# A change to a kernel

A Trainium2 kernel in raw Bass. Each change is traced through the code before it is run; then its result is given, and at the end why.

## The inputs

From the reference program:

~~~python
D_MODEL = 1024
BATCH = 1
SEQ = 512
DEPTH = 2
N_MIXERS = 2
N_A = (DEPTH + 1) // 2
N_B = DEPTH // 2
EPS = 1e-6
M_HEADS = 8
M_DV = D_MODEL // M_HEADS
M_DK = M_DV // 2
M_CHUNK = 128
GATE_CAP = 15.0
A_IN = 2 * M_HEADS * M_DK + 2 * D_MODEL + 2 * M_HEADS
G_CHUNK = 128
G_FFN = 4 * D_MODEL
G_HALF = G_FFN // 2
G_GROUP = 128
G_GROUPS = G_HALF // G_GROUP
FFN_HIDDEN = 4 * D_MODEL
DEPTH_2 = 1
Q_BLOCK = 128
H_A = 8
QK_NOPE = 128
QK_ROPE = 64
V_DIM = 128
Q_LORA = 256
KV_LORA = 128
ROPE_THETA = 10000.0
H_B = 16
KV_B = 4
GROUP = H_B // KV_B
HD_B = 64
WINDOW = 128
NUM_BUCKETS = 32
MAX_DISTANCE = 128
D_FF = 2816
CONV_W = 3
W_IN_SIZES = (Q_LORA, KV_LORA + QK_ROPE, H_B * HD_B, KV_B * HD_B, KV_B * HD_B, D_MODEL, D_MODEL)
W_IN_COLS = sum(W_IN_SIZES)
W_IN_SPLITS = tuple(int(s) for s in np.cumsum(W_IN_SIZES)[:-1])
_drawn_inputs = setup_inputs
def setup_inputs(seed=0):
    out = dict(first_inputs(seed))
    for name, value in second_inputs(seed + 1).items():
        if name != "x":
            out[name + "_2"] = value
    return out
def setup_inputs(seed=0):
    import zlib
    import numpy as np
    out = dict(_drawn_inputs(seed))
    spreads = {}
    factors = {'b_b_in': 7.853,
     'b_ln_g': 3.307,
     'b_ln_b': 8.0,
     'norm1_g_2': 5.248,
     'q_a_norm_g_2': 8.0,
     'kv_a_norm_g_2': 8.0,
     'sinks_2': 8.0,
     'conv_b_2': 19.99,
     'norm2_g_2': 7.882}
    for name, (base, spread) in spreads.items():
        noise = np.random.default_rng([zlib.crc32(name.encode()), seed]).standard_normal(out[name].shape)
        drawn = base * np.exp(spread * noise) if base else spread * noise
        out[name] = __import__('jax').numpy.asarray(drawn.astype(out[name].dtype))
    for name, factor in factors.items():
        out[name] = (out[name] * factor).astype(out[name].dtype)
    return out
~~~

## The kernel

This version passes the check below. Parts that the changes do not touch are left out, as marked.

~~~python
import math
from contextlib import ExitStack
import numpy as np
import concourse.bass as bass
from concourse import mybir
F32 = mybir.dt.float32
F32R = mybir.dt.float32r
I32 = mybir.dt.int32
ALU = mybir.AluOpType
ACT = mybir.ActivationFunctionType
AX = mybir.AxisListType.X
P = 128
S = 512
D = 1024
KB = D // P
NC = S // P
# ... lines 17 to 66 left out
def program(nc, A, out):
    ctx = ExitStack()
    with ctx:
# ... lines 70 to 75 left out
        for name, kb in (("X", 16), ("H", 32), ("G", 32), ("U", 32), ("Y", 16), ("RAW", 16), ("WHI", 16),
                         ("WLO", 16), ("AD", 8), ("T", 8), ("S2", 4), ("C", 4)):
# ... lines 78 to 89 left out
        def sem(name):
            if name not in sems:
                sems[name] = ctx.enter_context(nc.semaphore(name))
            return sems[name]
# ... lines 94 to 103 left out
        T = [at(f"tmp{i}", "T", [P, S], F32, i * 2048) for i in range(4)]
        sqa = at("sq_sum", "S2", [P, S])
        diag = at("diag", "S2", [P, S], F32, 2048)
        rs_sb = at("rs_sb", "C", [P, S])
# ... lines 108 to 111 left out
        bandm = at("t5_row_sb", "C", [WH, 512], F32, 2048)
# ... lines 113 to 115 left out
        ones = sm("ones", [P, P])
# ... lines 117 to 126 left out
        bank = [ctx.enter_context(nc.psum_tensor(f"bank{i}", [P, S], F32)) for i in range(8)]
# ... lines 128 to 139 left out
        qT = at("q_T", "G", [P, 4, S])
        kT = at("k_T", "G", [P, 4, S], F32, 8192)
        v_tok = at("v_tok", "G", [P, NC, D], F32, 16384)
# ... lines 143 to 166 left out
        s_old = mx("s_old", [P, 4, NC])
        n_bd = mx("n_bd", [P, 4, 2])
        den = mx("den", [P, 8])
# ... lines 170 to 175 left out
        C_bd = at("C_bd", "C", [P, 4, 256])
        kw = at("kw", "S2", [P, 4 * P])
# ... lines 178 to 206 left out
        cos = at("cos", "C", [P, S])
        sin = at("sin", "C", [P, S], F32, 2048)
# ... lines 209 to 216 left out
        pt = rt + [at(f"probs_t{i}", "C", [P, S], F32, i * 2048) for i in range(2)]
# ... lines 218 to 350 left out
        def _(pe):
            def evacuated(bk, q):
                pe.wait_ge(sem(f"evac{bk}"), q + 1)
            def tile(t, s, q, hi, lo, kc=KB, tok=False, ready=None):
# ... lines 355 to 357 left out
                for b in range(2):
                    evacuated(2 * s + b, q)
                    for half in range(2 if tok else 1):
                        for k in range(kc):
# ... lines 362 to 369 left out
                            else:
                                bs = slice(b * P, b * P + P)
# ... lines 372 to 376 left out
            def ada_mm(a, s):
                pe.wait_ge(sem("ada_summed"), a + 1)
                for j in range(2):
                    mm = pe.matmul(bank[4 + s][:, j:j + 1], acc[:, s, j * P:j * P + P],
                                   ones[:, 0:1], start=True, stop=True)
                mm.then_inc(sem("ada_mm"), 1)
            def stats(name, blocks, skip=lambda b: False):
                for b, sq in enumerate(blocks):
# ... lines 385 to 387 left out
                    for c in range(NC):
                        mm = pe.matmul(stat[:, c:c + 1], sq[:, c * P:c * P + P], ones[:, 0:1],
# ... lines 390 to 392 left out
            def spread(name, out=None, dg=None):
                pe.wait_ge(sem("diag_ready"), NI[name] + 1)
                pe.matmul(RS[:] if out is None else out, ones[:], (diag if dg is None else dg)[:],
                          start=True, stop=True).then_inc(sem("rs_ready"), 1)
            def sums(half, n, sq, first=True, last=True):
                pe.wait_ge(sem(f"sq_ready{half}"), n + 1)
                for c in range(2):
                    mm = pe.matmul(bank[4 * half][:, c:c + 1], sq[:, half * HALF + c * P:half * HALF + c * P + P],
                                   ones[:, 0:1], start=(first and c == 0), stop=(last and c == 1), skip_group_check=True)
# ... lines 402 to 405 left out
            def spread_half(half, n):
                pe.wait_ge(sem(f"diag_ready{half}"), n + 1)
                pe.matmul(bank[4 * half][:, 0:HALF], ones[:], diag[:, half * HALF:half * HALF + HALF],
                          start=True, stop=True).then_inc(sem(f"rs_ready{half}"), 1)
            def pair(t, q, hi, lo, ready=None, between=None):
                for half in range(2):
                    hs = slice(half * HALF, half * HALF + HALF)
                    for m in range(4):
# ... lines 414 to 418 left out
                        bs = slice(b * P, b * P + P)
# ... lines 420 to 422 left out
                            ab = [(wh[:, k, bs], hi[:, k, hs]), (wh[:, k, bs], lo[:, k, hs]), (wl[:, k, bs], hi[:, k, hs])]
                            for j, (x, y) in enumerate(ab):
                                mm = pe.matmul(bank[4 * half + m][:, hs], x, y, start=(k == 0 and j == 0),
                                               stop=(k == KB - 1 and j == 2))
                        mm.then_inc(sem("block_done" if half else "half_done"), 1)
                        if between:
                            between(half, m)
            def boundary(name, t, q, hi, lo, before_second=None):
                kb_ = BOUNDS[name]
                def between(half, m):
                    if half == 0 and m == 3 and before_second:
                        before_second()
                    if half and m == 0:
                        sums(0, 9 * kb_, sqa)
                    if half and m == 1:
                        spread_half(0, 2 * kb_)
                pair(t, q, hi, lo, between=between)
                if name != "out2":
                    x_sums(name, 0)
                sums(1, 9 * kb_, sqa)
                if name != "out2":
                    spread_half(0, 2 * kb_ + 1)
                spread_half(1, 2 * kb_)
            def second_norm(name):
                def between(half, m):
                    if half == 0 and m:
                        x_sums(name, 1, [range(2), range(2, 6), range(6, KB)][m - 1])
                    if half == 0 and m == 3:
                        spread_half(1, 2 * BOUNDS[name] + 1)
                return between
            def h_halves(name):
                return [(sem(f"h_ready{half}"), 8 * BOUNDS[name]) for half in range(2)]
            def mixer():
                bcast = lambda x: x.broadcast_to([8, P])
                pe.wait_ge(sem("gw_split"), 1)
                for c in range(NC):
                    for k in range(KB):
                        h_c, l_c = h_hi[:, k, c * P:c * P + P], h_lo[:, k, c * P:c * P + P]
                        for j, (x, y) in enumerate([(h_c, gw_hi[:, k]), (h_c, gw_lo[:, k]), (l_c, gw_hi[:, k])]):
                            mm = pe.matmul(bank[4][:, c * 16:c * 16 + 16], x, y, start=(k == j == 0),
                                           stop=(k == KB - 1 and j == 2))
                mm.then_inc(sem("gates_mm"), 1)
                for b in range(4):
                    evacuated(b, N0["a_out"] // 4)
                for c in range(NC):
                    for pair in range(4):
                        mm = pe.transpose(bank[c][:, pair * P:pair * P + P], kT[:, pair, c * P:c * P + P], ident)
                    mm.then_inc(sem("k_turned"), 1)
                pe.wait_ge(sem("gates_ready"), 1)
                for c in range(NC):
                    pe.transpose(bank[5][0:8, c * P:c * P + P], in_g[:, c], ident)
                    mm = pe.transpose(bank[6][0:8, c * P:c * P + P], log_f[:, c], ident)
                mm.then_inc(sem("gates_turned"), 1)
                pe.wait_ge(sem("nm_ready"), 1)
                for h in range(8):
                    if h < 4:
                        pe.wait_ge(sem("k_tok"), h + 1)
                    else:
                        pe.wait_ge(sem("nm_copied"), h - 3)
                    pe.matmul(bank[h % 4][:], bcast(ident[0:8, h:h + 1]), nm8[:], start=True, stop=True)\
                        .then_inc(sem("nm_mm"), 1)
                pe.wait_ge(sem("gate_funcs"), 3)
                for a, src in enumerate([s8, lf8, em8]):
                    for c in range(NC):
                        o = 64 + (a * NC + c) * 8
                        pe.transpose(bank[7][:, o:o + 8], src[:, c * P:c * P + P], ident[0:8, 0:8])
                for h in range(8):
                    r = 64 * (h % 2)
                    mm = pe.matmul(bank[7][r:r + 64, 160 + 4 * (h // 2):164 + 4 * (h // 2)],
# ... lines 492 to 501 stand in the diff
                            r = slice(64 * (h % 2), 64 * (h % 2) + 64)
# ... lines 503 to 516 stand in the diff
                            h = 2 * j + hg
                            pe.matmul(bank[4 + hg][:, j * P:j * P + P], T[hg][:, j * P:j * P + P],
                                      v_tok[:, c, h * P:h * P + P], start=True, stop=True)
# ... lines 520 to 534 stand in the diff
                            pe.wait_ge(sem("m_gated"), 2 * c + hg)
# ... lines 536 to 541 stand in the diff
            for i, rows in enumerate(ROWS):
                n = sum(k for _, k in rows)
                mm = pe.transpose(bank[4][:, c0:c0 + n], rows_sb[i][0:n, :], ident[0:n, 0:n])
                c0 += n
            mm.then_inc(sem("cols_ready"), 1)
            pe.wait_ge(sem("ones_set"), 1)
            pe.wait_ge(sem("x_in"), 16 * NC)
            for b in range(KB):
                if b >= 4:
                    pe.wait_ge(sem("x_copied"), b - 3)
                for c in range(NC):
                    mm = pe.transpose(bank[b % 4][:, c * P:c * P + P], x_tok[:, c, b * P:b * P + P], ident)
                mm.then_inc(sem("x_turned"), 1)
                if b:
                    stats("x0", [T[k % 2] for k in range(KB)], lambda k, b=b: k != b - 1)
            stats("x0", [T[k % 2] for k in range(KB)], lambda k: k != KB - 1)
            for a in range(ADA_HEAD):
                ada_mm(a, a % 2)
            spread("x0")
            def a_in(i0, tok):
                def body(i):
                    for s in range(2):
                        tile(2 * (i + i0) + s, s, i + i0, h_hi, h_lo, tok=tok,
                             ready=[(sem("h_ready"), 0)] if s == 0 and i0 == 0 else None)
                        ada_mm(ADA_HEAD + 2 * (i + i0) + s, s)
                loop(pe, 2, body)
            a_in(0, False)
            a_in(2, True)
            a_in(4, False)
            mixer()
            t0, q0 = T0["a_out"], N0["a_out"] // 4
            pe.wait_ge(sem("mix_out"), 2 * NC)
            for i in range(2):
                tile(t0 + i, i % 2, q0 + i // 2, h_hi, h_lo, ready=None)
                ada_mm(20 + i, i % 2)
            pe.wait_ge(sem("t5_in"), 48)
            pe.matmul(bank[6][0:WH, :], relb[:], onehot[:], start=True, stop=True).then_inc(sem("t5_mm"), 1)
            def last_ada():
                for i in range(2, 4):
                    ada_mm(20 + i, i % 2)
                pe.wait_ge(sem("ada_added"), 1)
            boundary("a_out", t0 + 2, q0 + 1, h_hi, h_lo, before_second=last_ada)
            def ffn(name, first, ada):
                t0, q0 = T0[name], N0[name] // 4
                def group(g, ada=ada, last=False, after=None):
                    if after:
                        pair(t0, q0, h_hi, h_lo, after, second_norm(after))
                    for j in range(2 if after else 0, 6 if last else 8):
                        up = j < 4
                        ready = None
                        if j == 4:
                            ready = [(sem("ffn_g"), G0[name] + 4 + 8 * g)]
                        tile(t0 + 8 * g + j, j % 2, q0 + 4 * g + j // 2, h_hi if up else g_hi, h_lo if up else g_lo,
                             ready=ready)
                        if ada and (not last or j < 2):
                            ada_mm(22 + 8 * g + j, j % 2)
                group(0, after=first)
                with pe.Fori(1, 3) as g:
                    group(g)
                group(3, last=True)
                boundary(name, t0 + 30, q0 + 15, g_hi, g_lo)
            ffn("ffn0", "a_out", True)
            t0, q0 = T0["b_in"], N0["b_in"] // 4
            norm = second_norm("ffn0")
            for half in range(2):
                for s in range(2):
                    m = 2 * s + half
                    if half == 0:
                        pe.wait_ge(sem("split_done"), t0 + s + 1)
                    evacuated(m, q0)
# ... lines 612 to 653 left out
            pair(t0, q0, h_hi, h_lo, "ffn1", second_norm("ffn1"))
# ... lines 655 to 663 left out
            for c in range(NC):
                mm = pe.matmul(bank[4][:, c:c + 1], T[2][:, c * P:c * P + P], ones[:, 0:1], start=(c == 0),
# ... lines 666 to 704 left out
            def la_scores(u):
# ... lines 706 to 708 left out
                r = slice(64 * (h % 2), 64 * (h % 2) + 64)
                cs = slice(c * P, c * P + P)
                pe.matmul(bank[4 + u % 4][:], qn[:, h, cs], kn[:, h, :], start=True, stop=False)
                pe.matmul(bank[4 + u % 4][:], qr[r, h // 2, cs], krope[r, 0, :], start=False, stop=True)\
# ... lines 713 to 739 left out
            def wa_scores(u):
# ... lines 741 to 744 left out
                r = slice(64 * (h % 2), 64 * (h % 2) + 64)
# ... lines 746 to 798 left out
        def _(act):
# ... lines 800 to 816 left out
            def y_square(m, y, hs=slice(0, S)):
# ... lines 818 to 823 left out
            def boundary(name, u, q, y, shift):
                kb_ = BOUNDS[name]
                two = name != "out2"
                hs = [slice(half * HALF, half * HALF + HALF) for half in range(2)]
# ... lines 828 to 862 left out
                    rs_out(1, 2 * kb_)
                    hi(0, range(KB))
                    x_squares(1, range(KB))
                    rs_out(1, 2 * kb_ + 1)
                else:
                    hi(0, range(4))
                    y_square(2, y[2], hs[1])
                    hi(0, range(4, KB))
                    y_square(3, y[3], hs[1])
                    step_end(u, 1, q)
                    rs_out(1, 2 * kb_)
                hi(1, range(KB))
            act.wait_ge(sem("cols_copied"), 1)
            act.activation(c_act[:], col("c", 0, KB), ACT.Silu).then_inc(sem("c_act"), 1)
            for b in range(KB):
                act.wait_ge(sem("x_turned"), b + 1)
                act.activation(X[:, b], bank[b % 4][:], ACT.Copy).then_inc(sem("x_copied"), 1)
                act.wait_ge(sem("x_copied"), b + 1)
                if b >= 2:
                    act.wait_ge(sem("sq_used"), b - 1)
                else:
                    act.wait_ge(sem("cols_ready"), 1)
                act.activation(T[b % 2][:], X[:, b], ACT.Square).then_inc(sem("sq_ready"), 1)
            for s in range(2):
                act.wait_ge(sem(f"tile_in{s}"), 16)
                act.activation(w_hi[s][:], raw[s][:], ACT.Copy).then_inc(sem("hi_done"), 1)
            ada_in(ADA_HEAD, 0, ADA_HEAD)
            h_split(0)
            def a_in(i, kind, i0):
                for s in range(2):
                    q = i + i0
                    for b in range(2):
                        done(s, b, q)
                        src = bank[2 * s + b]
                        m = 2 * s + b
                        if kind == "q":
                            x = act.activation(qT[:, m], src[:], ACT.Copy)
                        elif kind == "k":
                            x = act.activation(kT[:, m], src[:], ACT.Copy, scale=DK ** -0.5)
                        elif kind == "v":
                            x = act.activation(v_tok[:, 2 * b:2 * b + 2, bass.ds((2 * i + s) * 256, 256)],
                                               src[:].rearrange("p (c n) -> p c n", c=2), ACT.Copy)
                        else:
                            x = act.activation(gate_o[:, bass.ds(4 * i + m, 1), :].rearrange("p a n -> p (a n)"),
                                               src[:], ACT.Sigmoid)
                        x.then_inc(sem(f"evac{2 * s + b}"), 1)
                    step_end(q, s, q)
                    ada_in(9 + 2 * q + s, 0, 9 + 2 * q + s)
            a_in(0, "q", 0)
            a_in(0, "k", 1)
            loop(act, 2, lambda i: a_in(i, "v", 2))
            loop(act, 2, lambda i: a_in(i, "o", 4))
            act.wait_ge(sem("gates_in"), 32)
            act.activation(gw_hi[:], gw_raw[:], ACT.Copy).then_inc(sem("gw_hi"), 1)
            for c in range(NC):
                act.wait_ge(sem("k_turned"), c + 1)
                act.activation(k_tok[:, c], bank[c][:], ACT.Copy).then_inc(sem("k_tok"), 1)
            act.wait_ge(sem("gate_args"), 1)
            act.activation(gate_t[:], gate_z[:], ACT.Tanh, scale=1.0 / CAP).then_inc(sem("gate_funcs"), 1)
            act.wait_ge(sem("gate_args"), 2)
            act.activation(neg_abs[:], neg_abs[:], ACT.Exp)
            act.drain()
            act.activation(ln1p[:], neg_abs[:], ACT.Ln, bias=1.0).then_inc(sem("gate_funcs"), 1)
            for h in range(8):
                act.wait_ge(sem("nm_mm"), h + 1)
                act.activation(neg_m[:, h].rearrange("p c t -> p (c t)"), bank[h % 4][:], ACT.Copy)\
                   .then_inc(sem("nm_copied"), 1)
            act.wait_ge(sem("gate_args"), 3)
            act.activation(lf8[:], lf8[:], ACT.Exp)
            act.activation(em8[:], em8[:], ACT.Exp)
# ... lines 933 to 946 stand in the diff
            u0, q0 = T0["a_out"] // 2, N0["a_out"] // 4
            for i in range(2):
                y_squares(i, [Y[:, 2 * i + b] for b in range(2)])
                step_end(u0, i, q0)
                ada_in(21 + i, 0, 21 + i)
            for i in range(2, 4):
                ada_in(21 + i, int(i == 3), 21 + i if i < 3 else 0)
            boundary("a_out", u0 + 1, q0 + 1, [Y[:, b] for b in range(4, KB)], 24)
            act.wait_ge(sem("t5_row"), 1)
            act.dma_start(t5_dram, bandm[:].unsqueeze(1).broadcast_to([WH, P, 512])).then_inc(sem("t5_out"), 16)
            def ffn(name, ada, shift):
                u0, q0 = T0[name] // 2, N0[name] // 4
                def hidden(m, j, ready, hs=slice(0, S), out_of=None, evac=True):
                    act.wait_ge(*ready)
                    t, i = T[m][:, hs], (bank[m] if out_of is None else bank[out_of])
                    r = act.activation(t, i[:, hs], ACT.Relu)
                    if evac:
                        r.then_inc(sem(f"evac{m}"), 1)
                    act.drain()
                    act.activation(t, t, ACT.Square)
                    act.drain()
                    act.activation(g_hi[:, 2 * j + m % 2, hs], t, ACT.Copy).then_inc(sem("ffn_ghi"), 1)
                def group(g, ada=ada, last=False, first=False):
                    if first:
                        for half in range(2):
                            for m in range(4):
                                ready = ((sem("block_done"), 4 * q0 + m + 1) if half
                                         else (sem("half_done"), PAIRS[name + " first"] + m + 1))
                                hidden(m, m // 2, ready, slice(half * HALF, half * HALF + HALF), 4 * half + m, half == 1)
                                if half and m % 2:
                                    step_end(u0, m // 2, q0)
                    for j in range(2 if first else 0, 6 if last else 8):
                        s, q = j % 2, q0 + 4 * g + j // 2
                        if last and j >= 4:
                            y_squares(s, [Y[:, 2 * (j - 4) + b] for b in range(2)])
                        if j < 4:
                            for b in range(2):
                                act.wait_ge(sem("ffn_g"), G0[name] + 8 * g + 2 * j + b + 1)
                                hidden(2 * s + b, j, (sem("block_done"), 4 * q + 2 * s + b + 1))
                        step_end(u0 + 4 * g + j // 2, s, q)
                        if ada and (not last or j < 1):
                            ada_in(23 + 8 * g + j, 1, 8 * g + j - 1)
                group(0, first=True)
                with act.Fori(1, 3) as g:
                    group(g)
                group(3, last=True)
                boundary(name, u0 + 15, q0 + 15, [Y[:, b] for b in range(4, KB)], shift)
            ffn("ffn0", True, 48)
            u0, q0 = T0["b_in"] // 2, N0["b_in"] // 4
            def v_gelu(i, s, b):
                m = 2 * s + b
                act.wait_ge(sem(f"evac{m}"), q0 + i + 2)
                act.activation(v_all[:, 2 * b:2 * b + 2, bass.ds((2 * i + s) * 256, 256)],
                               T[m][:].rearrange("p (c n) -> p c n", c=2), ACT.Gelu).then_inc(sem("v_gelu"), 1)
            for b in range(2):
                for s in range(2):
                    v_gelu(0, s, b)
                    if b:
                        w_split(u0, s, 4 * q0 + s + 3)
            with act.Fori(1, 4) as i:
                for s in range(2):
                    for b in range(2):
                        v_gelu(i, s, b)
                    step_end(u0 + i, s, q0 + i)
            def b_in_u(i):
                for s in range(2):
                    for b in range(2):
                        m = 2 * s + b
                        done(s, b, q0 + 4 + i)
                        act.activation(u_T[:, bass.ds(4 * i + m, 1), :].rearrange("p a n -> p (a n)"), bank[m][:],
# ... lines 1017 to 1033 left out
            for i in range(4):
# ... lines 1035 to 1047 left out
                if i == 0:
                    for half in range(2):
                        hs = slice(half * HALF, half * HALF + HALF)
                        for m in range(4):
# ... lines 1052 to 1055 left out
                            rows = slice(0, 64 if m == 3 else P)
# ... lines 1057 to 1109 left out
            for u in range(units + LA_LAG):
                if u < units:
# ... lines 1112 to 1114 left out
                    act.activation(T[u % 4][:], bank[4 + u % 4][:], ACT.Exp, bias=soft[:, 0, u % 8:u % 8 + 1], scale=scale,
# ... lines 1116 to 1120 left out
            for u in range(4, units + WA_LAG):
# ... lines 1122 to 1124 left out
                if h < WH and c == 0:
                    act.wait_ge(sem("wa_max"), h + 1)
                    i0 = 4 * (h % 2)
                    for k in range(NC):
                        n, i = 256 if k in (0, NC - 1) else SPAN, i0 + k
                        act.activation(wa_p[:, i, 0:n], wa_p[:, i, 0:n], ACT.Exp, bias=soft[:, 0, i:i + 1],
                                       accum_out=soft[:, 1, i:i + 1])
                    act.activation(soft[:, 3, i0:i0 + 4], soft[:, 0, i0:i0 + 4], ACT.Exp, bias=sink[:, h:h + 1])
# ... lines 1133 to 1176 left out
        def _(dve):
# ... lines 1178 to 1219 left out
            def boundary(name, q, y, add, y_gain_, gain, shift):
                kb_ = BOUNDS[name]
                two = name != "out2"
                hs = [slice(half * HALF, half * HALF + HALF) for half in range(2)]
# ... lines 1224 to 1353 left out
            dve.memset(ones[:], 1.0)
# ... lines 1355 to 1370 left out
            def a_in(i, i0=0, gate=False):
                for s in range(2):
                    if i0 == 0 and isinstance(i, int) and i == 0 and s == 0:
                        ada_sum(ADA_HEAD, 0, ada_raw, (sem("ada_in"), 16))
                    else:
                        ada(ADA_HEAD + 2 * (i + i0) + s, s)
                    if gate:
                        for b in range(2):
                            m = 2 * s + b
                            dve.wait_ge(sem(f"evac{m}"), i + i0 + 2)
                            x = gate_o[:, bass.ds(4 * i + m, 1), :].rearrange("p a n -> p (a n)")
                            dve.tensor_scalar(x, x, V[:, bass.ds(COL["a_hnorm_g"] + 4 * i + m, 1)], None, ALU.mult)
                    w_rest(i + i0, s)
            a_in(0)
            loop(dve, 3, lambda i: a_in(i, 1))
            loop(dve, 2, lambda i: a_in(i, 4, True))
            ada_add(19, 1)
            dve.wait_ge(sem("gw_hi"), 1)
            dve.tensor_tensor(gw_lo[:], gw_raw[:], f32(gw_hi[:]), ALU.subtract).then_inc(sem("gw_split"), 1)
            dve.memset(C_bd[:], 0.0)
            dve.memset(n_bd[:], 0.0)
            dve.memset(m_prev[:, 0:1], 0.0)
            dve.wait_ge(sem("gates_mm"), 1)
            dve.tensor_tensor(gate_z[:], bank[4][:, 0:64].rearrange("p (c g) -> p c g", c=NC),
                              b_if[:].unsqueeze(1).broadcast_to([P, NC, 16]), ALU.add).then_inc(sem("gate_args"), 1)
            dve.wait_ge(sem("gate_funcs"), 1)
            dve.tensor_scalar(gate_t[:], gate_t[:], CAP, None, ALU.mult)
            dve.drain()
            f = gate_t[:, :, 8:16]
            dve.tensor_copy(in_g[:], gate_t[:, :, 0:8])
            dve.scalar_tensor_tensor(neg_abs[:], f, -1.0, f, ALU.mult, ALU.min).then_inc(sem("gate_args"), 1)
            dve.wait_ge(sem("gate_funcs"), 2)
            dve.scalar_tensor_tensor(log_f[:], f, 0.0, ln1p[:], ALU.min, ALU.subtract)
            dve.drain().then_inc(sem("gates_ready"), 1)
            dve.wait_ge(sem("gates_turned"), 1)
            dve.tensor_copy(s8[:], bank[5][0:8, :])
            dve.tensor_copy(lf8[:], bank[6][0:8, :])
            dve.drain()
            for c in range(NC):
                cs = slice(c * P, c * P + P)
                dve.tensor_tensor_scan(b8[:, cs], ones[0:8, :], lf8[:, cs], 0.0, ALU.mult, ALU.add)
            dve.drain()
            dve.tensor_tensor(s8[:], s8[:], b8[:], ALU.subtract)
            for c in range(NC):
                cs = slice(c * P, c * P + P)
                e = c * P + P - 1
                dve.drain()
                dve.tensor_tensor_scan(m8[:, cs], ones[0:8, :], s8[:, cs], m_prev[:, c:c + 1], ALU.mult, ALU.max)
                dve.drain()
                dve.tensor_tensor(m_prev[:, c + 1:c + 2], b8[:, e:e + 1], m8[:, e:e + 1], ALU.add)
            dve.drain()
            dve.tensor_scalar(nm8[:], m8[:], -1.0, None, ALU.mult).then_inc(sem("nm_ready"), 1)
            dve.scalar_tensor_tensor(em8[:], b8[:], -1.0, m8[:], ALU.mult, ALU.subtract)
            for c in range(NC):
                cs = slice(c * P, c * P + P)
                dve.tensor_scalar(lf8[:, cs], m8[:, cs], -1.0, m_prev[:, c:c + 1], ALU.mult, ALU.add)
            dve.drain()
            for c in range(NC):
                dve.tensor_copy(s_old8[:, c:c + 1], lf8[:, c * P + P - 1:c * P + P])
            dve.drain().then_inc(sem("gate_args"), 1)
            dve.wait_ge(sem("tok_mm"), 1)
            dve.tensor_copy(tok3[:].rearrange("p a c h -> p (a c h)"), bank[7][:, 64:160])
            dve.tensor_copy(s_old[:].rearrange("p a c -> p (a c)"), bank[7][:, 160:176])
            dve.wait_ge(sem("nm_copied"), 8)
            dve.tensor_copy(neg_m_last[:], neg_m[:, :, :, P - 1])
            dve.drain()
            dve.tensor_tensor(w_k[:], tok3[:, 0], neg_m_last[:].rearrange("p h c -> p c h"), ALU.add)\
               .then_inc(sem("gate_args"), 1)
            nm = neg_m[:].rearrange("p h c t -> p (h c) t")
            dve.tensor_tensor(nm, nm, keep_neg.unsqueeze(1).broadcast_to([P, 32, P]), ALU.add)
# ... lines 1441 to 1479 stand in the diff
                    for hg in range(2):
                        dve.tensor_tensor(v4(T[2 + hg]), v4(bank[2 + hg]),
                                          tok3[:, 1, c, hg:8:2].unsqueeze(2).broadcast_to([P, 4, P]), ALU.mult)
                    dve.tensor_tensor(den[:], bank[7][:, 200:208], tok3[:, 1, c], ALU.mult)
# ... lines 1484 to 1494 stand in the diff
                dve.tensor_tensor(den2[:], den2[:], tok3[:, 2, c], ALU.max)
                dve.drain()
                dve.reciprocal(rden[:], den2[:])
                for hg in range(2):
                    dve.wait_ge(sem("m_sq"), 2 * c + hg + 1)
                    dve.tensor_reduce(msq[:, hg:8:2], v4(bank[4 + hg]), AX, ALU.add)
                dve.drain()
                dve.tensor_tensor(msv[:], msq[:], rden[:], ALU.mult)
                dve.drain()
# ... lines 1504 to 1509 stand in the diff
                for hg in range(2):
# ... lines 1511 to 1516 stand in the diff
                       .then_inc(sem("m_gated"), 1)
                for hg in range(2):
                    dve.wait_ge(sem("m_hi"), 2 * c + hg + 1)
                    dve.tensor_tensor(h_lo[:, hg:8:2, cs], v4(T[2 + hg]), f32(h_hi[:, hg:8:2, cs]),
                                      ALU.subtract).then_inc(sem("mix_out"), 1)
            u0, q0 = T0["a_out"] // 2, N0["a_out"] // 4
            for i in range(2):
                if i == 0:
                    ada_sum(20, 0, ada_raw, (sem("ada_in"), 16 * 13))
                else:
                    ada(21, 1)
                for b in range(2):
                    y_block(i, b, q0, Y[:, 2 * i + b], False, True, i == b == 0)
                w_rest(u0, i)
            dve.wait_ge(sem("t5_mm"), 1)
            dve.tensor_tensor(bandm[:], bank[6][0:WH, :], bandm[:], ALU.add).then_inc(sem("t5_row"), 1)
            ada(22, 0)
            ada(23, 1)
            ada_add(23, 1)
            dve.drain().then_inc(sem("ada_added"), 1)
            y_gain(0, 0, 1, 16)
            h_gain(1, 0, 2, 32)
            y_gain(1, 0, 3, 40)
            dve.drain()
            boundary("a_out", q0 + 1, [Y[:, b] for b in range(4, KB)], False, ycol[:, 0], hcol[:, 1], 24)
            def ffn(name, with_ada, y_gain_, gain, shift):
                u0, q0 = T0[name] // 2, N0[name] // 4
                dve.memset(Y[:], 0.0)
                dve.drain()
                def rest(m, j, n_hi, hs=slice(0, S)):
                    dve.wait_ge(sem("ffn_ghi"), n_hi)
                    y = 2 * j + m % 2
                    return dve.tensor_tensor(g_lo[:, y, hs], T[m][:, hs], f32(g_hi[:, y, hs]), ALU.subtract)
                def group(g, last=False, first=False):
                    if first:
                        for half in range(2):
                            for m in range(4):
                                r = rest(m, m // 2, GHI0[name] - 4 + 4 * half + m + 1, slice(half * HALF, half * HALF + HALF))
                                if half:
                                    r.then_inc(sem("ffn_g"), 1)
                                if half and m % 2:
                                    w_rest(u0, m // 2)
                    for j in range(2 if first else 0, 6 if last else 8):
                        s, q = j % 2, q0 + 4 * g + j // 2
                        if with_ada and (not last or j < 2):
                            if first and j == 2:
                                ada_sum(24, 0, ada_raw, (sem("ada_in"), 16 * 17))
                            else:
                                ada(22 + 8 * g + j, s)
                        if with_ada and last and j == 2:
                            ada_add(47, 1)
                        for b in range(2):
                            if j < 4:
                                rest(2 * s + b, j, GHI0[name] + 8 * g + 2 * j + b + 1).then_inc(sem("ffn_g"), 1)
                            else:
                                y = 2 * (j - 4) + b
                                y_block(s, b, q, Y[:, y], True, last, y == 0)
                        w_rest(u0 + 4 * g + j // 2, s)
                group(0, first=True)
                with dve.Fori(1, 3) as g:
                    group(g)
                group(3, last=True)
                if with_ada:
                    h_gain(2, 1, 0, 48 + 8)
                    y_gain(2, 1, 1, 48 + 16)
                    h_gain(3, 1, 2, 48 + 32)
                    y_gain(3, 1, 3, 48 + 40)
                    dve.drain()
                boundary(name, q0 + 15, [Y[:, b] for b in range(4, KB)], True, y_gain_, gain, shift)
# ... lines 1586 to 1822 left out
        def _(pool):
# ... lines 1824 to 1826 left out
            def boundary(name, t):
                kb_ = BOUNDS[name]
                hs = slice(HALF, S)
                def half_power(half, n):
                    pool.wait_ge(sem(f"var_ready{half}"), n + 1)
                    c = slice(2 * half, 2 * half + 2)
# ... lines 1833 to 1853 left out
            for c in range(NC):
                pool.wait_ge(sem("m_var"), c + 1)
# ... lines 1856 to 1873 left out
def constants():
    eye = np.eye(P, dtype=np.float32)
    upper = np.triu(np.ones((P, P), np.float32))
# ... lines 1877 to 1906 left out
~~~

## The check

Each version is built for the chip and then run in the instruction-level simulator with its race detector on. The run must end, and the outputs must be finite and agree with the reference within bounds. A version can fail by a data race, a semaphore race, a deadlock, NaN or inf, wrong values, a read of memory that it has not written, or a refusal by the build. The simulator fills memory that was never written with NaN and refuses most reads of bytes that still belong to an earlier tile. The race detector takes semaphore waits and drains, with what follows from them, as order. Queue order serves between TensorE's matmuls and transposes, except in the row-tile case below; on another engine it does not order a compute instruction's write after an earlier compute instruction's read, whatever the distance. It also counts as data races, when nothing orders them, two engines on one PSUM bank and 32-partition quadrant, reads included; two matmuls from different row tiles of one tiling mode into one bank and quadrant; and two Pool instructions in which different Q7 cores both read or both write the same 16 partitions, the cores being counted from each operand's start partition. A wait on an engine's compute instruction covers its earlier compute instructions. Most reads of SBUF or PSUM bytes last written under another tensor's name are refused, padding included.

## Change 1, to the kernel above

~~~diff
--- before.py
+++ after.py
@@ -492,10 +492,10 @@
                                    ident[0:8, h:h + 1].broadcast_to([8, 64]), s_old8[:], start=True, stop=True)
                 mm.then_inc(sem("tok_mm"), 1)
                 pe.wait_ge(sem("nm_copied"), 8)
-                for c in range(NC):
+                def scores(c):
                     cs = slice(c * P, c * P + P)
-                    if c:
-                        pe.wait_ge(sem("m_cupd"), c)
+                    if c >= 2:
+                        pe.wait_ge(sem("m_cupd"), c - 1)
                     for hg in range(2):
                         for j in range(4):
                             h = 2 * j + hg
@@ -503,14 +503,23 @@
                             mm = pe.matmul(bank[hg][:, j * P:j * P + P], kT[r, h // 2, cs], qT[r, h // 2, cs],
                                            start=True, stop=True)
                         mm.then_inc(sem("m_st"), 1)
+                def from_state(c):
+                    pe.wait_ge(sem("m_cupd"), c)
+                    if c > 1:
+                        pe.wait_ge(sem("m_t"), 2 * c)
+                        pe.wait_ge(sem("m_den"), c)
+                    for pair in range(4):
+                        for hg in range(2):
+                            pe.matmul(bank[2 + hg][:, pair * P:pair * P + P], qT[:, pair, c * P:c * P + P],
+                                      C_bd[:, pair, hg * P:hg * P + P], start=True, stop=True)
+                        mm = pe.matmul(bank[7][:, 200 + 2 * pair:202 + 2 * pair], qT[:, pair, c * P:c * P + P],
+                                       n_bd[:, pair, :], start=True, stop=True)
+                    mm.then_inc(sem("m_qc"), 1)
+                def numerator(c):
                     if c:
-                        for pair in range(4):
-                            for hg in range(2):
-                                pe.matmul(bank[2 + hg][:, pair * P:pair * P + P], qT[:, pair, cs],
-                                          C_bd[:, pair, hg * P:hg * P + P], start=True, stop=True)
-                            mm = pe.matmul(bank[7][:, 200 + 2 * pair:202 + 2 * pair], qT[:, pair, cs], n_bd[:, pair, :],
-                                           start=True, stop=True)
-                        mm.then_inc(sem("m_qc"), 1)
+                        pe.wait_ge(sem("m_var"), c)
+                    if 1 <= c < NC - 1:
+                        pe.wait_ge(sem("m_cupd"), c + 1)
                     for hg in range(2):
                         pe.wait_ge(sem("m_p"), 2 * c + hg + 1)
                         for j in range(4):
@@ -520,15 +529,18 @@
                             mm = pe.matmul(bank[7][:, 216 + h:217 + h], T[hg][:, j * P:j * P + P], ones[:, 0:1],
                                            start=True, stop=True)
                         mm.then_inc(sem("m_num"), 1)
-                    if c < NC - 1:
-                        pe.wait_ge(sem("m_kw"), c + 1)
-                        pe.wait_ge(sem("m_p"), 2 * c + 2)
-                        for pair in range(4):
-                            k_p = kw[:, pair * P:pair * P + P]
-                            pe.matmul(bank[pair // 2][:, (pair % 2) * 256:(pair % 2) * 256 + 256], k_p,
-                                      v_tok[:, c, pair * 256:pair * 256 + 256], start=True, stop=True)
-                            mm = pe.matmul(bank[7][:, 224 + pair:225 + pair], k_p, ones[:, 0:1], start=True, stop=True)
-                        mm.then_inc(sem("m_kv"), 1)
+                def to_state(c):
+                    pe.wait_ge(sem("m_kw"), c + 1)
+                    pe.wait_ge(sem("m_p"), 2 * c + 2)
+                    if c:
+                        pe.wait_ge(sem("m_den"), c)
+                    for pair in range(4):
+                        k_p = kw[:, pair * P:pair * P + P]
+                        pe.matmul(bank[pair // 2][:, (pair % 2) * 256:(pair % 2) * 256 + 256], k_p,
+                                  v_tok[:, c, pair * 256:pair * 256 + 256], start=True, stop=True)
+                        mm = pe.matmul(bank[7][:, 224 + pair:225 + pair], k_p, ones[:, 0:1], start=True, stop=True)
+                    mm.then_inc(sem("m_kv"), 1)
+                def turn_hh(c):
                     for hg in range(2):
                         pe.wait_ge(sem("m_hh"), 2 * c + hg + 1)
                         if c or hg:
@@ -536,6 +548,18 @@
                         for j in range(4):
                             mm = pe.transpose(bank[6][:, j * P:j * P + P], T[2 + hg][:, j * P:j * P + P], ident)
                         mm.then_inc(sem("m_turned"), 1)
+                scores(0)
+                to_state(0)
+                numerator(0)
+                for c in range(NC):
+                    if c + 1 < NC:
+                        scores(c + 1)
+                        from_state(c + 1)
+                    if c + 1 < NC - 1:
+                        to_state(c + 1)
+                    turn_hh(c)
+                    if c + 1 < NC:
+                        numerator(c + 1)
             pe.wait_ge(sem("cst_in"), 16)
             pe.wait_ge(sem("rows_in"), 16 * sum(len(r) for r in ROWS))
             c0 = 0
@@ -933,14 +957,14 @@
             act.activation(s_old8[:], s_old8[:], ACT.Exp).then_inc(sem("gate_funcs"), 1)
             act.wait_ge(sem("gate_args"), 4)
             act.activation(w_k[:], w_k[:], ACT.Exp).then_inc(sem("gate_funcs"), 1)
-            for c in range(NC):
-                for hg in range(2):
-                    act.wait_ge(sem("m_a"), 2 * c + hg + 1)
-                    act.activation(T[hg][:], T[hg][:], ACT.Exp).then_inc(sem("m_e"), 1)
-                for hg in range(2):
+            for c in range(-1, NC):
+                for hg in range(2 if c >= 0 else 0):
                     act.wait_ge(sem("m_t"), 2 * c + hg + 1)
                     act.activation(bank[4 + hg][:], T[2 + hg][:], ACT.Square).then_inc(sem("m_sq"), 1)
-                for hg in range(2):
+                for hg in range(2 if c + 1 < NC else 0):
+                    act.wait_ge(sem("m_a"), 2 * c + hg + 3)
+                    act.activation(T[hg][:], T[hg][:], ACT.Exp).then_inc(sem("m_e"), 1)
+                for hg in range(2 if c >= 0 else 0):
                     act.wait_ge(sem("m_gated"), 2 * c + hg + 1)
                     act.activation(h_hi[:, hg:8:2, c * P:c * P + P],
                                    T[2 + hg][:].rearrange("p (h t) -> p h t", h=4), ACT.Copy).then_inc(sem("m_hi"), 1)
@@ -1441,39 +1465,40 @@
             dve.drain()
             dve.wait_ge(sem("gate_funcs"), 4)
             v4 = lambda t: t[:].rearrange("p (h t) -> p h t", h=4)
-            for c in range(NC):
-                cs = slice(c * P, c * P + P)
+            def decay(c):
                 for hg in range(2):
                     hs = slice(hg, 8, 2)
-                    if c:
-                        dve.wait_ge(sem("m_num"), 2 * c - 1 + hg)
                     dve.tensor_tensor(v4(T[hg]), neg_m[:, hs, c, :], tok3[:, 0, c, hs].unsqueeze(2).broadcast_to([P, 4, P]),
                                       ALU.add).then_inc(sem("m_a"), 1)
                 if c < NC - 1:
-                    if c:
-                        dve.wait_ge(sem("m_kv"), c)
                     dve.tensor_tensor(kw[:].rearrange("p (h d) -> p h d", h=8), k_tok[:, c].rearrange("p (h d) -> p h d", h=8),
                                       w_k[:, c].unsqueeze(2).broadcast_to([P, 8, DK]), ALU.mult).then_inc(sem("m_kw"), 1)
+            def decayed(c):
                 for hg in range(2):
                     dve.wait_ge(sem("m_e"), 2 * c + hg + 1)
                     dve.wait_ge(sem("m_st"), 2 * c + hg + 1)
                     dve.tensor_tensor(T[hg][:], bank[hg][:], T[hg][:], ALU.mult).then_inc(sem("m_p"), 1)
-                if c < NC - 1:
-                    dve.wait_ge(sem("m_kv"), c + 1)
-                    for pair in range(4):
-                        for i in range(2):
-                            r = slice(64 * i, 64 * i + 64)
-                            new = bank[pair // 2][r, (pair % 2) * 256 + i * P:(pair % 2) * 256 + i * P + P]
-                            C = C_bd[r, pair, i * P:i * P + P]
-                            nn, n_new = n_bd[r, pair, i:i + 1], bank[7][r, 224 + pair:225 + pair]
-                            if c == 0:
-                                dve.tensor_copy(C, new)
-                                dve.tensor_copy(nn, n_new)
-                            else:
-                                so = s_old[r, pair, c:c + 1]
-                                dve.scalar_tensor_tensor(C, C, so, new, ALU.mult, ALU.add)
-                                dve.scalar_tensor_tensor(nn, nn, so, n_new, ALU.mult, ALU.add)
-                    dve.drain().then_inc(sem("m_cupd"), 1)
+            def state(c):
+                dve.wait_ge(sem("m_kv"), c + 1)
+                for pair in range(4):
+                    for i in range(2):
+                        r = slice(64 * i, 64 * i + 64)
+                        new = bank[pair // 2][r, (pair % 2) * 256 + i * P:(pair % 2) * 256 + i * P + P]
+                        C = C_bd[r, pair, i * P:i * P + P]
+                        nn, n_new = n_bd[r, pair, i:i + 1], bank[7][r, 224 + pair:225 + pair]
+                        if c == 0:
+                            dve.tensor_copy(C, new)
+                            dve.tensor_copy(nn, n_new)
+                        else:
+                            so = s_old[r, pair, c:c + 1]
+                            dve.scalar_tensor_tensor(C, C, so, new, ALU.mult, ALU.add)
+                            dve.scalar_tensor_tensor(nn, nn, so, n_new, ALU.mult, ALU.add)
+                dve.drain().then_inc(sem("m_cupd"), 1)
+            decay(0)
+            decayed(0)
+            state(0)
+            for c in range(NC):
+                cs = slice(c * P, c * P + P)
                 dve.wait_ge(sem("m_num"), 2 * c + 2)
                 if c:
                     dve.wait_ge(sem("m_qc"), c)
@@ -1484,11 +1509,13 @@
                     dve.drain()
                     for hg in range(2):
                         dve.tensor_tensor(T[2 + hg][:], T[2 + hg][:], bank[4 + hg][:], ALU.add).then_inc(sem("m_t"), 1)
-                    dve.tensor_tensor(den[:], den[:], bank[7][:, 216:224], ALU.add)
+                    dve.tensor_tensor(den[:], den[:], bank[7][:, 216:224], ALU.add).then_inc(sem("m_den"), 1)
                 else:
                     for hg in range(2):
                         dve.tensor_copy(T[2 + hg][:], bank[4 + hg][:]).then_inc(sem("m_t"), 1)
-                    dve.tensor_copy(den[:], bank[7][:, 216:224])
+                    dve.tensor_copy(den[:], bank[7][:, 216:224]).then_inc(sem("m_den"), 1)
+                if c + 1 < NC:
+                    decay(c + 1)
                 dve.drain()
                 dve.scalar_tensor_tensor(den2[:], den[:], -1.0, den[:], ALU.mult, ALU.max)
                 dve.drain()
@@ -1504,6 +1531,8 @@
                 dve.tensor_tensor(msv[:], msv[:], rden[:], ALU.mult)
                 dve.drain()
                 dve.tensor_scalar(msv[:], msv[:], 1.0 / DV, EPS, ALU.mult, ALU.add).then_inc(sem("m_var"), 1)
+                if c + 1 < NC:
+                    decayed(c + 1)
                 dve.wait_ge(sem("m_pow"), c + 1)
                 dve.tensor_tensor(rden[:], rden[:], rms8[:], ALU.mult)
                 dve.drain()
@@ -1511,6 +1540,8 @@
                     dve.tensor_tensor(v4(T[2 + hg]), v4(T[2 + hg]),
                                       rden[:, hg:8:2].unsqueeze(2).broadcast_to([P, 4, P]), ALU.mult)\
                        .then_inc(sem("m_hh"), 1)
+                if c + 1 < NC - 1:
+                    state(c + 1)
                 for hg in range(2):
                     dve.wait_ge(sem("m_turned"), 2 * c + hg + 1)
                     dve.tensor_tensor(v4(T[2 + hg]), v4(bank[6]), gate_o[:, hg:8:2, cs], ALU.mult)\
~~~

### Trace

1. The hunks, in diff order.
 - PE `scores(c)`: writes banks 0 and 1, increments `m_st`; its wait changes from `if c: m_cupd >= c` to `if c >= 2: m_cupd >= c - 1`.
 - PE `from_state(c)`: banks 2, 3 and bank 7 columns 200..207; waits `m_cupd`, then `m_t` and `m_den` only for `c > 1`; increments `m_qc`.
 - PE `numerator(c)`: banks 4, 5 and bank 7 columns 216..223; waits `m_var`, `m_cupd`, `m_p`; increments `m_num`.
 - PE `to_state(c)`: banks 0, 1 and bank 7 columns 224..227; waits `m_kw`, `m_p`, `m_den`; increments `m_kv`.
 - PE `turn_hh(c)`: bank 6. A new driver has a prologue of `scores(0)`, `to_state(0)`, `numerator(0)` and then a loop.
 - ACT: the loop runs from -1; Square of chunk c comes before Exp of chunk c+1.
 - DVE: `decay`, `decayed`, `state` become functions, with chunk c+1 interleaved into chunk c. `m_den` is a new semaphore.

2. PE queue by hand, NC = 4: scores(0), to_state(0), numerator(0); then scores(1), from_state(1), to_state(1), turn_hh(0), numerator(1); scores(2), from_state(2), to_state(2), turn_hh(1), numerator(2); scores(3), from_state(3), turn_hh(2), numerator(3); turn_hh(3).
 DVE: decay(0), decayed(0), state(0), then per c: numerator sums, `m_t`, `m_den`, decay(c+1), the variance, decayed(c+1), `m_hh`, state(c+1) for c+1 < 3, gating.

3. Does the order stall? On the first trip, scores(0) takes `m_st` to 2. decay(0) gives `m_a` 2 and `m_kw` 1; ACT at c = -1 waits `2 * c + hg + 3`, that is 1 and 2, and gives `m_e` 2. decayed(0) gives `m_p` 2, which releases to_state(0): `m_kv` 1. state(0) then raises `m_cupd` to 1, and numerator(0) raises `m_num` to 2.
 Next, DVE c=0 gives `m_t` 2, `m_den` 1, `m_a` 4, `m_kw` 2; ACT gives `m_sq` 2, `m_e` 4; `m_var` reaches 1; decayed(1) needs `m_st` 4, supplied by scores(1). to_state(1) needs `m_kw` 2, `m_p` 4, `m_den` 1, all supplied. state(1) raises `m_cupd` to 2; turn_hh(0) needs `m_hh`, given before state(1). numerator(1) needs `m_var` 1, `m_cupd` 2, `m_p` 4. No cycle. At the last trip numerator(3) skips `m_cupd` 4, which is never given. The counts close without deadlock.

4. `scores(1)`: are banks 0 and 1 free? They hold the output of to_state(0), `bank[pair // 2][:, (pair % 2) * 256:...]`, which DVE reads in state(0): `new = bank[pair // 2][r, ...]`, copied by `dve.tensor_copy(C, new)`. The old wait for c = 1 was `m_cupd >= 1`, given by the drain closing state(0). The new condition `if c >= 2` skips it.
 What has PE waited on before scores(1)? `m_kw >= 1`, `m_p >= 2` in to_state(0), then `m_p` 1 and 2 in numerator(0), where `if c:` and `1 <= c < NC - 1` are both false. The DVE increments behind these are decay(0) and decayed(0), all earlier than state(0) in the DVE stream. So nothing orders DVE's 16 copies before PE's write `bank[hg][:, j * P:j * P + P]`. from_state(1) does wait on `m_cupd` 1, but it follows scores(1) in the queue.
 The overlap is on the same bytes: scores(1) covers all 512 columns of banks 0 and 1, and state(0) reads the diagonal 64-partition halves of each 256-column group. This is a write after a read with no order, and an engine pair on one bank and quadrant.

5. Do later chunks have the same hole? scores(2) asks only for `m_cupd >= 1`, yet it overwrites banks read by state(1). numerator(1), earlier in the queue, waits `m_cupd >= c + 1` = 2, which closes it. scores(3) follows numerator(2), which waited for 3. Only c = 1 is open, because numerator(0) has no such wait.

6. numerator(0) on bank 7: it writes columns 216..223 after to_state(0) has signalled `m_kv`. state(0) meanwhile reads `bank[7][r, 224 + pair:225 + pair]`. Columns are disjoint, but the Trainium skill's PSUM page says the guard must be per bank and quadrant, not per address. In the old order DVE finished nothing here early either, but numerator preceded the state matmuls, so `m_kv` covered it. Now `1 <= c` exempts chunk 0. A second unordered pair.

7. from_state(1) on bank 7: it waits `m_cupd >= 1`, while DVE at c=0 still has `dve.tensor_copy(den[:], bank[7][:, 216:224])` ahead. The `m_den` wait is under `if c > 1`, so it is skipped; to_state(1) has it, but later in the queue. Columns 200..207 are written against a read of 216..223 in one bank: a third unordered pair. For c = 2 the waits `m_t` 4 and `m_den` 2 cover both the bank 2/3 reads and the bank 7 reads.

8. Remaining places. T[0], T[1] rewritten by decay(c+1): numerator(c) read them, and `m_num >= 2 * c + 2` was awaited first; closes. `kw` in decay(c+1): last read by to_state(c), whose `m_kv` state(c) awaited; closes. For decay(3) kw is untouched.
 Banks 4, 5: numerator(c+1) overwrites the squares that `tensor_reduce` read before `m_var` c+1; `wait_ge(sem("m_var"), c)` with c one higher covers it.
 C_bd: state(2) rewrites it after from_state(2) read it; `m_kv` 3 comes from to_state(2), later on PE, and the PSUM page says matmuls complete in program order. Closed.
 T[2], T[3] at chunk c+1: the previous `m_hi` waits precede them in the DVE stream, and turn_hh's reads are covered by `m_turned`. The PE write of bank 6 keeps its `m_gated` wait.

9. Weighing. The counts allow the run to proceed, and operands stay legal. The fault in step 4 is present on every schedule as an unordered pair on identical bytes, and steps 6 and 7 add PSUM bank conflicts. If scores(1) actually overtakes the copies, C_bd would also be wrong, but the race detector is expected to report first. numerator(0) against state(0) on bank 7 is the earliest met, with scores(1) right behind. The forecast is a data race.

Verdict before the run: it fails with a data race (chance of passing: 4 in 100).

### Result

The version failed with a data race.

~~~text
PsumBankConflict: PSUM bank conflict (core 0): DVE READ(bank7) and the earlier PE WRITE(bank7) both use PSUM bank 7, partitions 0-31, and nothing orders them: the earlier instruction is PE instruction #1049 and engine DVE is only synchronized with PE instructions through #1041.
Prior Instruction I-1497 :  PE Matmult out=[dt.float32@bank7_set+222:[[512, 128], [1, 1]]] in=[dt.float32@ones_85_set:[[128, 128], [1, 1]], dt.float32@tmp0_62_set+384:[[512, 128], [1, 128]]] start_tensor_calc=True stop_tensor_calc=True tile_size=(128, 128) tile_position=(0, 0)  update:S[m_num]++1
Current Instruction I-13390 : DVE TensorCopy out=[dt.float32@n_bd_118_set:[[8, 64], [1, 1]]] in=[dt.float32@bank7_set+224:[[512, 64], [1, 1]]] 
~~~

## Trying a fix

Step 6 names this pair: PE I-1497 (#1049), numerator(0) at bank 7 column 222, against DVE I-13390 reading column 224 in state(0), synchronized only through #1041. Steps 4 and 7 need the same cure. Separately, h_lo's reads of T[2 + hg] lost their order before the next chunk's writes.

~~~diff
--- before.py
+++ after.py
@@ -506,7 +506,6 @@
                 def from_state(c):
                     pe.wait_ge(sem("m_cupd"), c)
-                    if c > 1:
-                        pe.wait_ge(sem("m_t"), 2 * c)
-                        pe.wait_ge(sem("m_den"), c)
+                    pe.wait_ge(sem("m_t"), 2 * c)
+                    pe.wait_ge(sem("m_den"), c)
                     for pair in range(4):
                         for hg in range(2):
@@ -519,5 +518,5 @@
                     if c:
                         pe.wait_ge(sem("m_var"), c)
-                    if 1 <= c < NC - 1:
+                    if c < NC - 1:
                         pe.wait_ge(sem("m_cupd"), c + 1)
                     for hg in range(2):
@@ -1500,4 +1499,5 @@
             for c in range(NC):
                 cs = slice(c * P, c * P + P)
+                dve.drain()
                 dve.wait_ge(sem("m_num"), 2 * c + 2)
                 if c:
~~~

numerator(0) now waits for `m_cupd` 1, which also puts scores(1) after state(0). from_state(1) waits for `m_t` 2 and `m_den` 1, which need only `m_num` 2, so no cycle arises. The drain restores the order that `m_p` gave when `decayed` followed `h_lo`. No increment changes, so the counts still close. What remains is a hazard in lines left out, or one missed in the interleaving. Chance of passing: 87 in 100.

The patched version passed the check.

The run confirms that the three edits together leave no reported fault; none was tested alone, and the patched version was not run on a chip. The patch cures the fault but gives up overlap of `numerator(0)` and `scores(1)` with `state(0)`. The `m_t` wait at c = 1 and the drain at c = 0 are redundant. "Steps 4 and 7 need the same cure" is loose: step 7 needs `m_den`.

## Why change 1 failed

The check's own rule decides: two engines on one PSUM bank and quadrant must be ordered, whatever the columns. Before the change, the numerator matmuls preceded the state matmuls on PE, so DVE's `m_kv` wait covered them.

A chip would be harmed if the accesses overlap: the Trainium skill's PSUM page records `PSUM_COLLISION` and mostly wrong reads for a TensorE write against a VectorE read, disjoint columns included.

The trace in hindsight. Step 6 decided it, and step 9 rightly ranked that pair first. Step 8 is false at "the previous `m_hi` waits precede them": `m_hi` orders ACT's copy, not DVE's own `h_lo` subtraction, which reads `T[2 + hg]` last before chunk c+1 overwrites it; `m_num` and `m_qc` trace back to DVE work before that read. The patched version adds `dve.drain()` there. Of the 16 copies in step 4, which are all unordered before `scores(1)`, 8 read banks 0 and 1, and the other 8 read bank 7.

The other suspected pairs were not run to a message. In the patched version `scores(1)` follows the `m_cupd` wait of `numerator(0)`, and `from_state` always waits for `m_den`, so neither remains. The failing run shows only that execution got as far as `state(0)`; the pass, whose added waits leave step 3's order of work possible, bears out that the counts close.

To carry over. When matmuls are reordered around a hand-off to another engine, recheck for each PSUM bank and quadrant, first trip included, which wait orders the new neighbour, even at other columns. Where a loop is pipelined, also check that an engine's own last read of a buffer is covered before it overwrites it.
